# A change to a kernel

A Trainium2 kernel in Tile for eight cores. Each change is traced through the code before it is run; then its result is given, and at the end why.

## The inputs

From the reference program:

~~~python
D_MODEL = 1024
BATCH = 1
SEQ = 512
DEPTH = 2
DEC_BATCH = 1
DEC_SEQ = 1024
PAST_LEN = 128
HEAD_DIM = 64
GRID_W = 64
A_HEADS = 8
A_KV_HEADS = 2
A_ROPE_THETA = 10000.0
A_Q_BLOCK = 128
B_HEADS = 8
B_PATTERNS = ((128, 1), (512, 4), (2048, 16))
B_ROPE_THETA = 500000.0
B_ROPE_DIMS = HEAD_DIM // 4
B_Q_BLOCK = 64
C_HEADS = 12
C_WIN_H = 8
C_WIN_W = 16
D_GROUPS = 4
D_GROUP_DIM = 64
A_WIDTH = A_HEADS * HEAD_DIM
A_KV_WIDTH = A_KV_HEADS * HEAD_DIM
B_WIDTH = B_HEADS * HEAD_DIM
C_WIDTH = C_HEADS * HEAD_DIM
D_WIDTH = D_GROUPS * D_GROUP_DIM
AB_SPLITS = (A_WIDTH, A_KV_WIDTH, A_KV_WIDTH, A_WIDTH, B_WIDTH, B_WIDTH, B_WIDTH, B_WIDTH)
AB_IN = sum(AB_SPLITS)
AB_OUT = A_WIDTH + B_WIDTH
CD_SPLITS = (C_WIDTH, C_WIDTH, C_WIDTH, C_WIDTH, D_WIDTH, D_WIDTH)
CD_IN = sum(CD_SPLITS)
CD_OUT = C_WIDTH + D_WIDTH
N_EVEN = (DEPTH + 1) // 2
N_ODD = DEPTH // 2
EPS = 1e-6
NEG_INF = -1e30
kernel_name = 'hybrid_bidir_encoder_two_groups'
_drawn_inputs = setup_float32
def setup_float32(seed: int = 0) -> dict:
    key = jax.random.key(0)
    ks = jax.random.split(key, 16)
    f32 = jnp.float32
    d = D_MODEL
    return {
        'x_prompt': jax.random.normal(ks[0], (BATCH, SEQ, d), f32),
        'x_sample': jax.random.normal(ks[1], (DEC_BATCH, DEC_SEQ, d), f32),
        'c_prompt': jax.random.normal(ks[2], (BATCH, d), f32),
        'c_sample': jax.random.normal(ks[3], (DEC_BATCH, d), f32),
        'pre_g': 1.0 + 0.1 * jax.random.normal(ks[4], (DEPTH, d), f32),
        'post_g': 1.0 + 0.1 * jax.random.normal(ks[5], (DEPTH, d), f32),
        'ada_w': 0.3 * d ** -0.5 * jax.random.normal(ks[6], (DEPTH, d, 3 * d), f32),
        'ada_b': 0.01 * jax.random.normal(ks[7], (DEPTH, 3 * d), f32),
        'w_in_ab': d ** -0.5 * jax.random.normal(ks[8], (N_EVEN, d, AB_IN), f32),
        'w_out_ab': AB_OUT ** -0.5 * jax.random.normal(ks[9], (N_EVEN, AB_OUT, d), f32),
        'qn_a': 1.0 + 0.1 * jax.random.normal(ks[10], (N_EVEN, HEAD_DIM), f32),
        'kn_a': 1.0 + 0.1 * jax.random.normal(ks[11], (N_EVEN, HEAD_DIM), f32),
        'w_in_cd': d ** -0.5 * jax.random.normal(ks[12], (N_ODD, d, CD_IN), f32),
        'w_out_cd': CD_OUT ** -0.5 * jax.random.normal(ks[13], (N_ODD, CD_OUT, d), f32),
        'rpb_c': 0.1 * jax.random.normal(ks[14], (N_ODD, C_HEADS, 2 * C_WIN_H - 1, 2 * C_WIN_W - 1), f32),
        'lin_d': D_WIDTH ** -0.5 * jax.random.normal(ks[15], (N_ODD, D_WIDTH, D_WIDTH), f32),
    }
def setup_float32(seed=0):
    import zlib
    import numpy as np
    out = dict(_drawn_inputs(seed))
    spreads = {}
    factors = {'ada_b': 3.288, 'qn_a': 8.0, 'kn_a': 8.0, 'rpb_c': 8.0}
    for name, (base, spread) in spreads.items():
        noise = np.random.default_rng([zlib.crc32(name.encode()), seed]).standard_normal(out[name].shape)
        drawn = base * np.exp(spread * noise) if base else spread * noise
        out[name] = __import__('jax').numpy.asarray(drawn.astype(out[name].dtype))
    for name, factor in factors.items():
        out[name] = (out[name] * factor).astype(out[name].dtype)
    return out
def setup_inputs():
    return {k: jnp.asarray(v).astype(jnp.bfloat16) for k, v in setup_float32(0).items()}
~~~

## The kernel

This version passes the check below. Parts that the changes do not touch are left out, as marked.

~~~python
import math
import numpy as np
import ml_dtypes
from concourse import mybir
import concourse.bass as bass
BF = mybir.dt.bfloat16
F32 = mybir.dt.float32
AF = mybir.ActivationFunctionType
AX = mybir.AxisListType
OP = mybir.AluOpType
NEG = -1e30
EPS = 1e-6
G8 = [list(range(8))]
def input_shard_spec():
    return {
        "ada_w": (None, None, ("core_a", "core_b", "hbm")),
        "ada_b": (None, ("core_a", "core_b", "hbm")),
    }
def _bf(a):
    return np.ascontiguousarray(np.asarray(a, np.float64)).astype(np.float32).astype(ml_dtypes.bfloat16)
def _ln2_pair():
    best = None
    for ka in range(128):
        a = 1.0 + ka / 128.0
        b = float(_bf([math.log(2.0) / a])[0])
        e = abs(a * b - math.log(2.0))
        if best is None or e < best[0]:
            best = (e, a, b)
    return best[1], best[2]
def _consts():
    I = np.eye(128)
    J = I[::-1]
# ... lines 33 to 42 left out
    RA = np.zeros((64, 64))
# ... lines 44 to 46 left out
    RB = np.zeros((64, 64))
    for d in range(16):
        RB[(d + 8) % 16, d] = 1
    Z = np.zeros((64, 64))
# ... lines 51 to 53 left out
    C64 = np.cos(2 * np.pi * np.outer(k, k) / 64) / 8
    S64 = np.sin(2 * np.pi * np.outer(k, k) / 64) / 8
    c["C64"] = np.block([[C64, Z], [Z, C64]])
    c["S64"] = np.block([[S64, Z], [Z, S64]])
    p = np.arange(128)[:, None]
    f = np.arange(384)[None, :] - 64
    c["BM"] = np.where((f >= p) & (f <= p + 128), 0.0, NEG)
    def m23(R, ch):
        tq = 512 * ch + 4 * np.arange(128)
        tk = 4 * np.arange(16 * R)
        d = np.abs(tq[:, None] - tk[None, :])
        cnt = (d <= 256).astype(int) + (d % 16 == 0)
        return np.choose(cnt, [NEG, 0.0, lb])
    c["M23S"] = np.concatenate([m23(16, 0), m23(16, 1)], 1)
    c["M23P"] = m23(8, 0)
    pos = np.arange(1024)
    row, col = pos // 64, pos % 64
    inva = 10000.0 ** (-np.arange(0, 32, 2) / 32)
    invb = 500000.0 ** (-np.arange(0, 16, 2) / 16)
    cA = np.zeros((64, 1024)); sA = np.zeros((64, 1024))
    cB = np.ones((64, 1024)); sB = np.zeros((64, 1024))
    for d in range(64):
        ang = (row if d < 32 else col) * inva[d % 16]
        cA[d] = np.cos(ang)
        sA[d] = np.sin(ang) * (-1 if d % 32 < 16 else 1)
    for d in range(16):
        ang = pos * invb[d % 8]
        cB[d] = np.cos(ang)
        sB[d] = np.sin(ang) * (-1 if d < 8 else 1)
    c["COS1"] = np.concatenate([cA, cB]); c["SIN1"] = np.concatenate([sA, sB])
    c["COS2"] = np.concatenate([cB, cA]); c["SIN2"] = np.concatenate([sB, sA])
    def order(R):
        if R == 16:
            return [(i // 8, i % 8) for i in range(128)]
        return [((i % 64) // 8, 8 * (i // 64) + i % 8) for i in range(128)]
    def cmask(R):
        cb = 128 // R
        od = order(R)
        krev = np.array([od[127 - i][0] for i in range(128)])
        kcev = np.array([od[127 - i][1] for i in range(128)])
        out = []
        def blk(qb, kb, edge):
            ccols = []
            for qr, qc in od:
                r0 = min(max(qr - 4, 0), R - 8)
                rv = (krev >= r0) & (krev < r0 + 8)
                Q = qb * cb + qc
                K = kb * cb + kcev
                c0 = min(max(Q - 8, 0), 48) if edge else Q - 8
                cv = (K >= c0) & (K < c0 + 16)
                ccols.append(np.where(rv & cv, 0.0, NEG))
            return np.stack(ccols, 0)[::-1, ::-1]
        nb = 64 // cb
        std = [blk(100 + dlt, 100, False) for dlt in (1, 0, -1)]
        e0 = [blk(0, 0, True), blk(0, 1, True)]
        e1 = [blk(nb - 1, nb - 2, True), blk(nb - 1, nb - 1, True)]
        ng = np.full((128, 128), NEG)
        u1 = std + e0 + e1
        nl = nb // 2
        def loc(hi):
            o = []
            for q in range(nl):
                row = std
                if hi == 0 and q == 0:
                    row = [ng] + e0
                if hi == 1 and q == nl - 1:
                    row = e1 + [ng]
                o.append(row)
            if nl == 4:
                o = [o[0], o[1], o[3]]
            return [b for row in o for b in row]
        return np.concatenate(u1, 1), [np.concatenate(loc(h), 1) for h in range(2)]
    uS, lS = cmask(16)
    uP, lP = cmask(8)
    c["CM"] = np.concatenate([uP, uS], 1)
    c["CL"] = np.concatenate([np.concatenate([lP[h], lS[h]], 1) for h in range(2)], 0)
    return c
_C = _consts()
_FIRST = ["I", "ONE"]
_SMALL = ["O64", "R1", "NI", "IA", "BM", "M23S", "M23P", "J", "C64", "S64"]
_ROPE = ["COS1", "SIN1"]
def _dft():
    tS = np.array([w * 64 + r * 8 + c for r in range(8) for w in range(16) for c in range(8)])
    tP = np.array([w * 64 + r * 8 + c for r in range(8) for w in range(8) for c in range(8)])
    aS = 2 * np.pi * ((tS[:, None] * tS[None, :]) % 1024) / 1024
    aP = 2 * np.pi * ((tP[:, None] * tP[None, :]) % 512) / 512
    S = np.stack([np.cos(aS), -np.sin(aS)]) / 32.0
    P = np.stack([np.cos(aP), -np.sin(aP)]) / math.sqrt(512.0)
    return _bf(S), _bf(P)
def kernel(tc, ins, outs):
    nc = tc.nc
    V, A_, P_, T_, S_ = nc.vector, nc.scalar, nc.gpsimd, nc.tensor, nc.sync
    pid = nc.partition_id()
    hi = pid // 4
    lo4 = pid % 4
    from contextlib import ExitStack
    import itertools
    es = ExitStack()
    sb = es.enter_context(tc.tile_pool(name="sb", bufs=1))
    wk = es.enter_context(tc.tile_pool(name="wk", bufs=2))
    pp = es.enter_context(tc.tile_pool(name="pp", bufs=2, space=bass.MemoryType.PSUM))
    A_.preload_act_table_set("natural_log_exp_and_others")
    def after(ins_, dep):
        tc.add_manual_dep(ins_.ins, dep.ins.name, mybir.DependencyInfo(mybir.DependencyClass.Sync, mybir.DependencyReason.DATA),
                          reason="load order")
        return ins_
    def behind(ins_, dep):
        tc.add_manual_dep(ins_.ins, dep.ins.name, mybir.DependencyInfo(mybir.DependencyClass.NoSync, mybir.DependencyReason.DATA),
                          reason="issue order")
        return ins_
    ahead, lastmm = [None], [None]
    paced = []
    def pace(ins_):
        if len(paced) >= 2:
            after(ins_, paced[-2])
        paced.append(ins_)
        return ins_
    def ps_s():
        return pp.tile([128, 1024], F32, tag="s", name="ps_s")
    def ps_o():
        return pp.tile([128, 512], F32, tag="o", name="ps_o")
    def ps_p(dt=F32, n=512):
        return pp.tile([128, n], dt, tag="p", name="ps_p")
    def mm(out, l, r, st=True, sp=True, skip=False):
        lastmm[0] = T_.matmul(out, lhsT=l, rhs=r, start=st, stop=sp, skip_group_check=skip)
        if ahead[0] is not None:
            behind(lastmm[0], ahead[0])
        return lastmm[0]
    TK = (64, 128)
    NS = (512, 1024)
    XP = sb.tile([64, 1024], BF, tag="XP", name="XP")
    S_.dma_start(out=XP[:], in_=ins["x_prompt"][0].rearrange("(r c) d -> r c d", c=64)[:, bass.ds(pid * 8, 8), :])
    K = {}
    def load_consts(eng, names, nm):
        ws = [_C[k].shape[1] for k in names]
        d = nc.inline_tensor(_bf(np.concatenate([_C[k] for k in names], 1)), name="cst_" + nm)
        t = sb.tile([128, sum(ws)], BF, name="cst" + nm)
        i = eng.dma_start(out=t[:], in_=d[:, :])
        K["all_" + nm] = t
        o = 0
        for k, w in zip(names, ws):
            K[k] = t[:, o:o + w]
            o += w
        return i
    vc = sb.tile([16, 128], BF, name="vc")
    A_.dma_start(out=vc[0:8, :], in_=ins["c_prompt"][0].rearrange("(k p) -> k p", p=128))
    A_.dma_start(out=vc[8:16, :], in_=ins["c_sample"][0].rearrange("(k p) -> k p", p=128))
    load_consts(A_, _FIRST, "first")
    vr = sb.tile([38, 128], BF, name="vr")
    A_.dma_start(out=vr[32:38, :], in_=ins["ada_b"].rearrange("l (k p) -> (l k) p", p=128))
    A_.dma_start(out=vr[0:16, :], in_=ins["pre_g"].rearrange("l (k p) -> (l k) p", p=128))
    A_.dma_start(out=vr[16:32, :], in_=ins["post_g"].rearrange("l (k p) -> (l k) p", p=128))
    adwt = sb.tile([128, 2, 8, 384], BF, tag="DS", name="adwt")
    adw = [adwt[:, 0], adwt[:, 1]]
    S_.dma_start(out=adw[0], in_=ins["ada_w"][0].rearrange("(k p) c -> p k c", p=128))
    gq = sb.tile([128, 1], F32, name="gq")
    gk = sb.tile([128, 1], F32, name="gk")
    gqb = sb.tile([128, 1], BF, name="gqb")
    gkb = sb.tile([128, 1], BF, name="gkb")
    V.memset(gqb[:], 1.0)
    V.memset(gkb[:], 1.0)
    A_.dma_start(out=gqb[0:64, :], in_=ins["qn_a"][0].rearrange("(p o) -> p o", o=1))
    A_.dma_start(out=gkb[0:64, :], in_=ins["kn_a"][0].rearrange("(p o) -> p o", o=1))
    V.tensor_scalar(gq[:], gqb[:], 0.125, None, op0=OP.mult)
    V.tensor_copy(gk[:], gkb[:])
    epst = sb.tile([128, 1], F32, name="epst")
    V.memset(epst[:], EPS)
    epsq = sb.tile([128, 1], F32, name="epsq")
    V.memset(epsq[0:64], EPS)
    V.memset(epsq[64:128], 1.0)
    W0 = sb.tile([128, 8, 512], BF, tag="W", name="W0")
    wab = ins["w_in_ab"][0].rearrange("(k p) c -> p k c", p=128)
    offs = [(0, pid), (1280, pid), (512, hi), (1792, pid), (768, pid), (2816, pid), (640, hi), (2304, pid)]
    def load_w0(i):
        o, m = offs[i]
        return S_.dma_start(out=W0[:, :, i * 64:i * 64 + 64], in_=wab[:, :, bass.ds(m * 64 + o, 64)])
    load_w0(0)
    load_w0(1)
    XS = sb.tile([128, 1024], BF, tag="XS", name="XS")
    S_.dma_start(out=XS[:], in_=ins["x_sample"][0].rearrange("(r c) d -> r c d", c=64)[:, bass.ds(pid * 8, 8), :])
    X = (XP, XS)
    evP = sb.tile([128, 8, 512], BF, tag="evP", name="evP")
    evS = sb.tile([128, 2, 8, 512], BF, tag="evS", name="evS")
    def ag(dst, src, stream):
        with tc.collective(replica_groups=G8, shared_outs=[dst], sems=1, stream=stream) as cc:
            inc = cc.remote_dma_broadcast_einops(dst, src, remote_sem=cc.sems[0], repeat="R p f -> S p R f")
            cc.wait_inc(cc.sems[0], inc, acquire=[dst])
    def gather(s, xn):
        if s == 0:
            ag(evP[:], xn[:].rearrange("p k t -> p (k t)"), "P")
        else:
            for kh in range(2):
                ag(evS[:, kh], xn[:, 4 * kh:4 * kh + 4].rearrange("p k t -> p (k t)"), f"S{kh}")
    def hsrc(s, k, r=None):
        if s == 0:
            v = evP[:, :, k * 64:(k + 1) * 64]
        else:
            v = evS[:, k // 4, :, (k % 4) * 128:(k % 4 + 1) * 128]
        return v if r is None else v[:, r]
    pv = ps_p(BF, 1024)
    T_.transpose(pv[:, 0:16], vc[:], K["I"][0:16, 0:16])
    cx = sb.tile([128, 16], F32, name="cx")
    V.tensor_scalar(cx[:], pv[:, 0:16], -40.0, None, op0=OP.max)
    cs = sb.tile([128, 16], F32, name="cs")
    A_.activation(cs[:], cx[:], AF.Exp, scale=-1.0)
    V.tensor_scalar(cs[:], cs[:], 1.0, None, op0=OP.add)
    V.reciprocal(cs[:], cs[:])
    csl = sb.tile([128, 2, 8], BF, name="csl")
    V.tensor_tensor(csl[:].rearrange("p a b -> p (a b)"), cs[:], cx[:], op=OP.mult)
    pv = ps_p(BF, 1024)
    T_.transpose(pv[:, 0:38], vr[:], K["I"][0:38, 0:38])
    vec = sb.tile([128, 38], F32, name="vec")
    V.tensor_copy(vec[:], pv[:, 0:38])
    mods = []
    def mod_l(l):
        ps = ps_p()
        for b in range(3):
            for k in range(8):
                mm(ps[:, b * 2:b * 2 + 2], adw[l][:, k, b * 128:(b + 1) * 128], csl[:, :, k], k == 0, k == 7)
        mine = sb.tile([128, 3, 2], F32, name=f"mm{l}")
        V.tensor_tensor(mine[:], ps[:, 0:6].rearrange("p (b c) -> p b c", c=2),
                        vec[:, 32 + 3 * l:35 + 3 * l].unsqueeze(2).broadcast_to([128, 3, 2]), op=OP.add)
        allm = sb.tile([128, 8, 6], F32, name=f"ma{l}")
        ag(allm[:], mine[:].rearrange("p b c -> p (b c)"), "M")
        mv = allm[:].rearrange("p r (b c) -> p (r b) c", c=2)
        sh = mv[:, 0:8, :]
        Aw = sb.tile([128, 8, 2], F32, name=f"Aw{l}")
        V.tensor_scalar(Aw[:], mv[:, 8:16, :], 1.0, None, op0=OP.add)
        V.tensor_tensor(Aw[:], Aw[:], vec[:, 8 * l:8 + 8 * l].unsqueeze(2).broadcast_to([128, 8, 2]), op=OP.mult)
        Gw = sb.tile([128, 8, 2], F32, name=f"Gw{l}")
        V.tensor_tensor(Gw[:], mv[:, 16:24, :], vec[:, 16 + 8 * l:24 + 8 * l].unsqueeze(2).broadcast_to([128, 8, 2]), op=OP.mult)
        mods.append((sh, Aw, Gw))
    def rms_col(src, tk, nm):
        junk = wk.tile([128, 1024], BF, tag="sq", name="junk", bufs=1)
        ss = sb.tile([128, 1], F32, name=nm)
        A_.activation(junk[0:tk], src, AF.Square, accum_out=ss[0:tk])
        A_.activation(ss[0:tk], ss[0:tk], AF.Ln, bias=epst[0:tk], scale=1.0 / 1024)
        A_.activation(ss[0:tk], ss[0:tk], AF.Exp, scale=-0.5)
        return ss[0:tk]
    def flip(src, tk):
        pt = ps_p(BF, 1024)
        for k in range(8):
            t = T_.transpose(pt[:, k * tk:(k + 1) * tk], src[0:tk, k * 128:(k + 1) * 128], K["I"][0:tk, 0:tk])
            if ahead[0] is not None:
                behind(t, ahead[0])
        return pt
    def x_norm(s):
        tk = TK[s]
        ss = rms_col(X[s][:], tk, f"ss{s}")
        xh = wk.tile([128, 1024], BF, tag="pT", name="xh", bufs=3)
        V.tensor_scalar(xh[0:tk], X[s][:], ss, None, op0=OP.mult)
        return flip(xh, tk)
    def x_copy(s, pt):
        xn = wk.tile([128, 8, TK[s]], BF, tag=f"xn{s}", name="xn", bufs=1)
        cp = V.tensor_copy(xn[:], pt[:, 0:8 * TK[s]].rearrange("p (k t) -> p k t", k=8))
        return xn, cp
# ... lines 310 to 316 left out
    rope = sb.tile([128, 2, 1024], BF, tag="rope", name="rope")
    after(S_.dma_start(out=rope[:], in_=rope_d[:, :].rearrange("p (a b) -> p a b", a=2)), cpP)
# ... lines 319 to 327 left out
    def aug(nm, n, v):
        t = sb.tile([65, n], BF, name=nm)
        P_.memset(t[64:65, :], v)
        return t
# ... lines 332 to 335 left out
    VAB = [sb.tile([128, NS[s] // 128, 192], BF, tag=f"VAB{s}", name=f"VAB{s}") for s in range(2)]
    VN = [sb.tile([128, NS[s] // 128, 128], BF, tag=f"VN{s}", name=f"VN{s}") for s in range(2)]
# ... lines 338 to 340 left out
    gt = [sb.tile([128, NS[s]], BF, tag=f"gt{s}", name=f"gt{s}") for s in range(2)]
    def proj(rhs, W, col, m=128, n=512, po=ps_p):
        ps = po()
        for k in range(8):
            mm(ps[0:m, 0:n], W[:, k, col:col + m], rhs(k), k == 0, k == 7)
        return ps
    def gate_evac(ps, dst, m=128, n=512):
        gv = wk.tile([128, 512], BF, tag="gv", name="gv")
        V.tensor_scalar(gv[0:m, 0:n], ps, -40.0, None, op0=OP.max)
        ex = wk.tile([128, 512], F32, tag="t2", name="ex")
        A_.activation(ex[0:m, 0:n], gv[0:m, 0:n], AF.Exp, scale=-1.0)
        A_.activation(ex[0:m, 0:n], ex[0:m, 0:n], AF.Ln, bias=1.0)
        sg = wk.tile([128, 512], BF, tag="eg", name="sg")
        A_.activation(sg[0:m, 0:n], ex[0:m, 0:n], AF.Exp, scale=-1.0)
        P_.tensor_tensor(dst, gv[0:m, 0:n], sg[0:m, 0:n], op=OP.mult)
    hnP = sb.tile([128, 8, 512], BF, tag="WUU", name="hnP")
    hnS = sb.tile([128, 8, 1024], BF, tag="Wo1", name="hnS")
    def l0_h(s):
        sh, Aw, _ = mods[0]
        hn = hnP if s == 0 else hnS
        for k in range(8):
            o = hn[:, k, :].rearrange("p (w r c) -> p w r c", r=8, c=8)
            i = hsrc(s, k).rearrange("p r (w c) -> p w r c", c=8)
            if s == 1 and k in (2, 5):
                A_.activation(o, i, AF.Identity, bias=sh[:, k, s:s + 1], scale=Aw[:, k, s:s + 1])
            else:
                r = V.tensor_scalar(o, i, Aw[:, k, s:s + 1], sh[:, k, s:s + 1], op0=OP.mult, op1=OP.add)
        return r
    def weave(*gens):
        gens = [[w, g] for w, g in gens]
        while gens:
            for e in list(gens):
                for _ in range(e[0]):
                    try:
                        next(e[1])
                    except StopIteration:
                        gens.remove(e)
                        break
    def run(g):
        for _ in g:
            pass
    def l0_qk(c):
# ... lines 383 to 385 left out
        sl = slice(512 * h, 512 * h + 512)
        rhs = lambda k: hn[:, k, :]
        aux = []
        for i, (col, g) in enumerate(((0, gq), (128, gk))):
            ps = proj(rhs, W0, col)
            sq = wk.tile([128, 512], BF, tag="eg", name="sqq")
            A_.activation(sq[:], ps[:], AF.Square)
            qs = wk.tile([128, 512], BF, tag="qs", name="qs")
            V.tensor_scalar(qs[:], ps[:], g[:], None, op0=OP.mult)
            t1 = wk.tile([128, 512], F32, tag="t1", name="t1")
# ... lines 396 to 398 left out
        for i, (sq, qs, t1) in enumerate(aux):
# ... lines 400 to 404 left out
            rinv = wk.tile([128, 512], F32, tag="rq", name="rq", bufs=1)
            A_.activation(rinv[:], mq, AF.Ln, bias=epsq[:])
            A_.activation(rinv[:], rinv[:], AF.Exp, scale=-0.5)
            t2 = wk.tile([128, 512], F32, tag="t2", name="t2")
# ... lines 409 to 413 left out
    def l0_vg(c):
# ... lines 415 to 417 left out
        sl = slice(512 * h, 512 * h + 512)
        rhs = lambda k: hn[:, k, :]
        for q0 in range(0, 4, 2):
            pv_ = ps_p()
            for q in range(2):
                for k in range(8):
# ... lines 424 to 433 left out
    def rows_to(dst, mt, n0, n):
        for i in range(n):
            mm(dst[64:65, i * 128:(i + 1) * 128], mt[:, n0 + i:n0 + i + 1], K["NI"])
    def attnA_max(s):
        n = NS[s]
        nt = n // 128
        m = wk.tile([128, 8], BF, tag="mA", name="mA")
# ... lines 441 to 446 left out
        for b in range(n // 512):
            pr = ps_p()
            rows_to(pr, m, 4 * b, 4)
            A_.copy(qA[s][64:65, b * 512:(b + 1) * 512], pr[64:65, :])
        yield
    def attnA(s):
        n = NS[s]
        nt = n // 128
        os_ = [ps_o() for _ in range(n // 512)]
        for t in range(nt):
            c, q = t // 4, t % 4
# ... lines 458 to 460 left out
            pT = wk.tile([128, 1024], BF, tag="pT", name="pT", bufs=3)
# ... lines 462 to 467 left out
    r1row = sb.tile([65, 1024], BF, tag="r1row", name="r1row")
    def attnB_parts(s):
        n = NS[s]
        R = n // 64
        nt = n // 128
        nh = n // 512
        m1 = wk.tile([128, 8], BF, tag="mB1", name="mB1")
        m2 = wk.tile([128, 8], BF, tag="mB2", name="mB2")
        q_, k_ = qB[s], kB[s]
        W = 16 * R
        def win(j):
            w = min(max(2 * j - 1, 0), R - 4)
            return w * 64, (w - (2 * j - 1)) * 64 + 64
        def cls(t, q, g=None):
            return t[:, q:n:4] if g is None else t[:, 512 * g + q:512 * g + 512:4]
        mk = (lambda c: K["M23S"][:, c * 256:(c + 1) * 256]) if s == 1 else (lambda c: K["M23P"])
        for g in range(nh):
            ps = ps_s()
            for jj in range(4):
                j = 4 * g + jj
                w, bo = win(j)
                o = ps[:, jj * 256:(jj + 1) * 256]
                mm(o, q_[:, 128 * j:128 * j + 128], k_[:, w:w + 256], True, False)
                mm(o, K["I"], K["BM"][:, bo:bo + 256], False, True)
            V.reduce_max(m1[:, 4 * g:4 * g + 4], ps[:].rearrange("p (a b) -> p a b", a=4), axis=AX.X)
            yield
            ps = ps_s()
            for q in range(4):
                o = ps[:, q * W:(q + 1) * W]
                mm(o, cls(q_, q, g), cls(k_, q), True, False)
                mm(o, K["IA"], mk(g), False, True)
            V.reduce_max(m2[:, 4 * g:4 * g + 4], ps[:, 0:4 * W].rearrange("p (a b) -> p a b", a=4), axis=AX.X)
            yield
        for g in range(nh):
            pr = ps_p()
            rows_to(pr, m1, 4 * g, 4)
            A_.copy(r1row[64:65, g * 512:(g + 1) * 512], pr[64:65, :])
            pr = ps_p()
            rows_to(pr, m2, 4 * g, 4)
            qv = q_[64:65, g * 512:(g + 1) * 512].rearrange("p (i q) -> p q i", q=4)
            V.tensor_tensor(qv, pr[64:65, :].rearrange("p (q i) -> p q i", q=4),
                            r1row[64:65, g * 512:(g + 1) * 512].rearrange("p (i q) -> p q i", q=4), op=OP.min)
        yield "max"
        os_ = [ps_o() for _ in range(nh)]
        first = [True] * nh
        for g in range(nh):
            ps = ps_s()
            for q in range(4):
                o = ps[:, q * W:(q + 1) * W]
                mm(o, cls(k_, q, g), cls(q_, q), True, False)
                mm(o, K["IA"], mk(g), False, True)
            pT = wk.tile([128, 1024], BF, tag="pT", name="pT", bufs=3)
            A_.activation(pT[:, 0:4 * W], ps[:, 0:4 * W], AF.Exp)
            for q in range(4):
                for b in range(nh):
                    mm(os_[b][:, q:512:4], VAB[s][:, 4 * g + q, 64:192], pT[:, q * W + b * 128:q * W + b * 128 + 128],
                       first[b], False, True)
                    first[b] = False
            yield
        for g in range(nh):
            ps = ps_s()
            for jj in range(4):
                j = 4 * g + jj
                w, bo = win(j)
                o = ps[:, jj * 256:(jj + 1) * 256]
                mm(o, k_[:, 128 * j:128 * j + 128], q_[:, w:w + 256], True, False)
                mm(o, K["I"], K["BM"][:, bo:bo + 256], False, True)
            pT = wk.tile([128, 1024], BF, tag="pT", name="pT", bufs=3)
            A_.activation(pT[:], ps[:], AF.Exp)
            for jj in range(4):
                j = 4 * g + jj
                w, _ = win(j)
                for b in range(nh):
# ... lines 541 to 544 left out
                    mm(os_[b][:, x0 - 512 * b:x1_ - 512 * b], VN[s][:, j, :],
                       pT[:, jj * 256 + x0 - w:jj * 256 + x1_ - w], False, last, True)
            yield
        stash(s, os_, 64)
        yield
    def upto_max(g):
        for v in g:
            if v == "max":
                return
            yield
    stg = [(sb.tile([128, NS[s]], BF, tag=f"rd{s}", name=f"rd{s}"), sb.tile([128, NS[s]], BF, tag=f"ot{s}", name=f"ot{s}")) for s in range(2)]
    def stash(s, os_, lo):
        rd, ot = stg[s]
        for b, o in enumerate(os_):
            sl = slice(b * 512, (b + 1) * 512)
            ld = wk.tile([128, 512], F32, tag="t1", name="ld")
            A_.activation(ld[lo:lo + 64], o[64 - lo:128 - lo, :], AF.Ln)
            V.tensor_tensor(ot[lo:lo + 64, sl], o[lo:lo + 64, :], gt[s][lo:lo + 64, sl], op=OP.mult)
            A_.activation(rd[lo:lo + 64, sl], ld[lo:lo + 64], AF.Exp, scale=-1.0)
    def mix0(s):
        rd, ot = stg[s]
        mt = sb.tile([128, 8, TK[s]], BF, tag=f"mx{s}", name=f"mx{s}")
        for b in range(NS[s] // 512):
            sl = slice(b * 512, (b + 1) * 512)
            V.tensor_tensor(mt[:, :, b * 64:(b + 1) * 64].rearrange("p r (w c) -> p w r c", c=8),
                            ot[:, sl].rearrange("p (w r c) -> p w r c", r=8, w=8),
                            rd[:, sl].rearrange("p (w r c) -> p w r c", r=8, w=8), op=OP.mult)
        return mt
    def a2a(pairs, stream):
        with tc.collective(replica_groups=G8, shared_outs=[d for d, _ in pairs], sems=len(pairs), stream=stream) as cc:
            incs = [cc.remote_dma_broadcast_einops(d, s_, remote_sem=cc.sems[i], rearrange="R P S F -> S P R F")
                    for i, (d, s_) in enumerate(pairs)]
            for i, (d, _) in enumerate(pairs):
                cc.wait_inc(cc.sems[i], incs[i], acquire=[d])
    Wo0 = sb.tile([128, 8, 1024], BF, tag="Wo0", name="Wo0")
    x1t = [sb.tile([TK[s], 1024], BF, name=f"x1t{s}") for s in range(2)]
    Gb = {}
    def gate_rows(l):
        gw = wk.tile([128, 2, 8], BF, tag="gw", name="gw")
        V.tensor_copy(gw[:], mods[l][2][:].rearrange("p k s -> p s k"))
        pg = ps_p(BF, 1024)
        T_.transpose(pg[0:16, 0:128], gw[:].rearrange("p s k -> p (s k)"), K["I"])
        gr = wk.tile([16, 128], BF, tag="eg", name="gr")
        V.tensor_copy(gr[:], pg[0:16, 0:128])
        scr = nc.dram_tensor(f"gate_scr{l}", [2, 1024], BF, kind="Internal")
        S_.dma_start(out=scr[:, :].rearrange("s (k p) -> (s k) p", p=128), in_=gr[:])
        for s in range(2):
            g = sb.tile([128, 1024], BF, tag=f"Gb{s}", name=f"Gb{l}{s}")
            S_.dma_start(out=g[:], in_=scr[s:s + 1, :].broadcast_to([128, 1024]))
            Gb[l, s] = g
    def out_norm(l, s, lhs, W, res, dst, psum=None):
        tk = TK[s]
        psum = psum or ps_o
        y = [psum(), psum()]
        for dh in range(2):
            for i in range(4):
                mm(y[dh][0:tk], lhs(i), W[:, i, dh * 512:(dh + 1) * 512], i == 0, False)
            yield
        for dh in range(2):
            for i in range(4, 8):
                mm(y[dh][0:tk], lhs(i), W[:, i, dh * 512:(dh + 1) * 512], False, i == 7)
            yield
        junk = wk.tile([128, 1024], BF, tag="sq", name="junk", bufs=1)
        yg = wk.tile([128, 1024], BF, tag="z", name="yg", bufs=1)
        s2 = sb.tile([128, 2], F32, name=f"so{l}{s}")
        ss = s2[0:tk, 0:1]
        for b in range(2):
            b0, b1 = slice(512 * b, 512 * b + 512), slice(512 - 512 * b, 1024 - 512 * b)
            A_.activation(junk[0:tk, b0], y[b][0:tk], AF.Square, accum_out=s2[0:tk, b:b + 1])
            V.tensor_tensor(yg[0:tk, b1], y[1 - b][0:tk], Gb[l, s][0:tk, b1], op=OP.mult)
        yield
        V.tensor_tensor(ss, s2[0:tk, 0:1], s2[0:tk, 1:2], op=OP.add)
        A_.activation(ss, ss, AF.Ln, bias=epst[0:tk], scale=1.0 / 1024)
        A_.activation(ss, ss, AF.Exp, scale=-0.5)
        for dh in range(2):
            sl = slice(512 * dh, 512 * dh + 512)
            V.scalar_tensor_tensor(dst[0:tk, sl], yg[0:tk, sl], ss, res[0:tk, sl], op0=OP.mult, op1=OP.add)
            yield dh
    def l0_out(s, mt):
        tk = TK[s]
        rc = sb.tile([128, 8, tk], BF, tag=f"rc{s}", name=f"rc{s}")
        a2a([(rc[:], mt[:])], "PS"[s] + "a")
        yield
        sh1, Aw1, _ = mods[1]
        on = out_norm(0, s, lambda i: rc[:, i, :], Wo0, X[s], x1t[s])
        for _ in range(4):
            next(on)
        yield
        next(on)
        yield
        run(on)
        ss = rms_col(x1t[s][:], tk, f"sn{s}")
        xh = wk.tile([128, 1024], BF, tag="sq", name="xh", bufs=1)
        V.tensor_scalar(xh[0:tk], x1t[s][:], ss, None, op0=OP.mult)
        yield
        pt = flip(xh, tk)
        h = wk.tile([128, 8, tk], BF, tag=f"xn{s}", name="h", bufs=1)
# ... lines 642 to 650 left out
    xnS, cpS = x_copy(1, ptS)
    behind(cpS, hP)
    gather(1, xnS)
    prj = l0_qk(0)
    next(prj)
    next(prj)
    vgp = l0_vg(0)
    weave((1, prj), (1, vgp))
    mark0 = lastmm[0]
    l0_h(1)
    after(S_.dma_start(out=adw[1], in_=ins["ada_w"][1].rearrange("(k p) c -> p k c", p=128)), mark0)
    for half in range(2):
        after(S_.dma_start(out=Wo0[64 * half:64 * half + 64],
                           in_=ins["w_out_ab"][0, 512 * half:512 * half + 512, :].rearrange("(r p) d -> p r d", p=64)), mark0)
    bP, bS = attnB_parts(0), attnB_parts(1)
    def seqn(*gens):
        for g in gens:
            yield from g
    weave((1, seqn(l0_qk(1), l0_qk(2))), (1, seqn(attnA_max(0), upto_max(bP))))
    mark1 = lastmm[0]
    gate_rows(0)
    mod_l(1)
    aM = attnA_max(1)
    weave((1, itertools.islice(aM, 8)), (1, seqn(l0_vg(1), l0_vg(2))), (2, seqn(attnA(0), bP)))
    mark2 = lastmm[0]
    mtP = mix0(0)
    hdone = [None]
    outP = l0_out(0, mtP)
    next(outP)
    bM = upto_max(bS)
    next(bM)
    ahead[0] = lastmm[0]
    next(outP)
    ahead[0] = lastmm[0]
    run(aM)
    next(bM)
    ahead[0] = lastmm[0]
    next(bM)
    next(outP)
    run(bM)
    W1 = sb.tile([128, 8, 704], BF, tag="W1", name="W1")
    wcd = ins["w_in_cd"][0].rearrange("(k p) c -> p k c", p=128)
# ... lines 693 to 695 left out
        pace(after(S_.dma_start(out=W1[:, :, i * 64:i * 64 + 64], in_=wcd[:, :, bass.ds(o, 64)]), mark0))
    WUU = sb.tile([128, 2, 2048], BF, tag="WUU", name="WUU")
    WU = WUU[:, 0].rearrange("p (k c) -> p k c", k=8)
    pace(after(S_.dma_start(out=WU, in_=wcd[:, :, 3072:3328]), mark1))
    LIN = sb.tile([128, 2, 64], BF, name="LIN")
    after(S_.dma_start(out=LIN[:], in_=ins["lin_d"][0].rearrange("(t p) e -> p t e", p=128)[:, :, bass.ds(lo4 * 64, 64)]), mark1)
    seld = nc.inline_tensor(np.array([[1, 0]] * 4 + [[0, 1]] * 4, np.float32), name="cst_sel")
    selt = sb.tile([128, 2], F32, name="selt")
# ... lines 704 to 708 left out
    TB = []
    def tables(u):
        rp = sb.tile([1, 15, 31], BF, name=f"rp{u}")
        hsel = pid if u == 0 else lo4 + 8
        after(S_.dma_start(out=rp[:], in_=ins["rpb_c"][0, bass.ds(hsel, 1)]), mark1)
        pad = sb.tile([1, 15, 64], BF, tag="Tt", name=f"pad{u}")
        P_.memset(pad[:], 0.0)
        P_.tensor_copy(pad[:, :, 0:31], rp[:])
        scr = nc.dram_tensor(f"rpb_scr{u}", [36 * 64], BF, kind="Internal")
        scv = scr[:].rearrange("(o f) -> o f", o=1)
        after(S_.dma_start(out=scv[:, 0:512], in_=zer_d[:, 0:512]), mark1)
        after(S_.dma_start(out=scv[:, 1472:2304], in_=zer_d[:, 0:832]), mark1)
        S_.dma_start(out=scv[:, 512:1472], in_=pad[:].rearrange("o a b -> o (a b)"))
        tb = []
        for s in range(2):
            R = 8 if s == 0 else 16
            gpb = 128 // R // 8
            T = sb.tile([128, R * 64], BF, tag="Tt", name=f"T{u}{s}")
# ... lines 727 to 731 left out
            if u == 0:
                B = sb.tile([128, 896], BF, name=f"TB{u}{s}")
                after(S_.dma_start(out=B[:], in_=cm_d[:, s * 896:(s + 1) * 896]), mark1)
                order = (0, 1, 2, 1, 2, 0, 1)
            else:
                w0, w1 = ((0, 768), (768, 1920))[s]
                B = sb.tile([128, w1 - w0], BF, name=f"TB{u}{s}")
                after(S_.dma_start(out=B[:], in_=cl_d[bass.ds(hi * 128, 128), w0:w1]), mark1)
                order = (0, 1, 2) * (2 if s == 0 else 3)
            Tv = T[:].rearrange("p (w g c) -> p g w c", g=8, c=8)
            for i, d in enumerate(order):
                sl = slice(i * 128, i * 128 + 128)
                tt = P_.tensor_tensor(B[:, sl].rearrange("p (g w c) -> p g w c", w=R, c=8), Tv[:, d * gpb:(d + 1) * gpb],
                                 B[:, sl].rearrange("p (g w c) -> p g w c", w=R, c=8), op=OP.add)
                if hdone[0] is not None:
                    behind(tt, hdone[0])
            tb.append(B)
        TB.append(tb)
# ... lines 750 to 753 left out
    DS = sb.tile([128, 2, 8, 512], BF, tag="DS", name="DS")
    DP = sb.tile([128, 2, 4, 256], BF, tag="rope", name="DP")
    for a in range(2):
        pace(after(S_.dma_start(out=DP[:, a], in_=dP_d[a * 512:(a + 1) * 512, bass.ds(hi * 256, 256)].rearrange("(k p) f -> p k f", p=128)), mark2))
        for b in range(0, 8, 4):
            pace(after(S_.dma_start(out=DS[:, a, b:b + 4], in_=dS_d[a * 1024 + b * 128:a * 1024 + (b + 4) * 128, bass.ds(hi * 512, 512)].rearrange("(k p) f -> p k f", p=128)), mark2))
    Wo1 = sb.tile([128, 8, 1024], BF, tag="Wo1", name="Wo1")
    wout1 = ins["w_out_cd"][0]
    for b in range(0, 4, 2):
        pace(after(S_.dma_start(out=Wo1[:, b:b + 2], in_=wout1[128 * b:128 * b + 256, :].rearrange("(i p) d -> p i d", p=128)), mark2))
    pace(after(S_.dma_start(out=Wo1[0:64, 4:8], in_=wout1[768:1024, :].rearrange("(i p) d -> p i d", p=64)), mark2))
    pace(after(S_.dma_start(out=Wo1[64:128, 4:8], in_=wout1[512:768, :].rearrange("(i p) d -> p i d", p=64)), mark2))
    def fuse_lin():
        pm = ps_p()
        for t in range(2):
            mm(pm[:, t * 128:t * 128 + 64], K["C64"], LIN[:, t, :])
            mm(pm[:, t * 128 + 64:t * 128 + 128], K["S64"], LIN[:, t, :])
        MF = sb.tile([128, 2, 128], BF, name="MF")
        V.tensor_copy(MF[:].rearrange("p a b -> p (a b)"), pm[:, 0:256])
        WUT = WUU[:, 1].rearrange("p (t d) -> p t d", t=2)
        for t in range(2):
            pu = ps_p(BF, 1024)
            for k in range(8):
                T_.transpose(pu[:, k * 128:(k + 1) * 128], WU[:, k, t * 128:(t + 1) * 128], K["I"])
            V.tensor_copy(WUT[:, t], pu[:])
            yield
        for hh in range(2):
            pw = ps_p()
            for kk in range(4):
                k = 4 * hh + kk
# ... lines 784 to 787 left out
    aS = attnA(1)
    next(aS)
    next(aS)
    next(outP)
    next(aS)
    next(aS)
    next(aS)
    ahead[0] = lastmm[0]
    run(outP)
    tables(1)
    weave((2, aS), (1, fuse_lin()))
    run(bS)
    mtS = mix0(1)
    VL, VM = [None, None], [None, None]
    def l1_vtiles(s):
        nb = NS[s] // 128
        VL[s] = sb.tile([128, nb, 320], BF, tag=f"VAB{s}", name=f"VL{s}")
        VM[s] = sb.tile([128, nb // 2, 128], BF, tag=f"VN{s}", name=f"VM{s}")
        P_.memset(VL[s][:, :, 64:128], 1.0)
        P_.memset(VM[s][:, :, 0:64], 1.0)
    g1t = [sb.tile([64, NS[s]], BF, tag=f"rd{s}", name=f"g1t{s}") for s in range(2)]
    g2t = [None, None]
    def back(t):
        return t.rearrange("p (b t) -> p b t", t=128)[:, :, ::-1]
    def l1_project(s):
# ... lines 813 to 818 left out
        nr = 512 // tk
        rhsb = [lambda k, b=b: hsrc(s, k)[:, b * nr:(b + 1) * nr] for b in range(n // 512)]
        nb = n // 512
        pA, pB = ps_s(), ps_s()
# ... lines 823 to 834 left out
        for b in range(n // 512):
# ... lines 836 to 850 left out
            yield
        rhs = lambda k: hsrc(s, k)[:, bass.ds(hi * 4, 4)]
        ps = proj(rhs, W1, 256, 64, half, ps_o if s else ps_p)
        V.tensor_scalar(back(q2[0:64, 0:half]), ps[0:64, 0:half].rearrange("p (b t) -> p b t", t=128), 0.125, None, op0=OP.mult)
        yield
    def l1_gates(s):
        half = NS[s] // 2
        rhs = lambda k: hsrc(s, k)[:, bass.ds(hi * 4, 4)]
        g2t[s] = sb.tile([128, half], BF, tag=f"gt{s}", name=f"g2t{s}")
        uf[s] = sb.tile([128, 8, TK[s]], BF, tag=f"ot{s}", name=f"uf{s}")
        P_.memset(uf[s][:], 0.0)
        gate_evac(proj(rhs, W1, 320, 128, half)[:, 0:half], g2t[s][:], 128, half)
        yield
    def v_evac(s, i0, ni, pv_):
        V.tensor_copy(VL[s][:, i0:i0 + ni, 0:64], pv_[:, :, 0:64])
        A_.copy(VL[s][:, i0:i0 + ni, 128:320], pv_[:, :, 64:256])
    def l1_values(s):
        nb = NS[s] // 128
        l1_vtiles(s)
        if s == 1:
            for i0 in range(0, nb, 2):
                p = ps_p()
                for i in range(2):
                    for k in range(8):
                        mm(p[:, i * 256:(i + 1) * 256], hsrc(1, k, i0 + i), W1[:, k, 448:704], k == 0, k == 7)
                v_evac(s, i0, 2, p[:].rearrange("p (i f) -> p i f", i=2))
                yield
        else:
            vz = []
            for j in range(2):
                ps = proj(lambda k: hsrc(0, k), W1, 448 + 128 * j)
                t = wk.tile([128, 512], BF, tag="qs", name="vz")
                (A_.copy if j else V.tensor_copy)(t[:], ps[:])
                vz.append(t)
                yield
            p = ps_p(BF, 1024)
            for i in range(4):
                for j in range(2):
                    w = T_.transpose(p[:, i * 256 + j * 128:i * 256 + j * 128 + 128], vz[j][:, i * 128:(i + 1) * 128], K["I"])
                    if ahead[0] is not None:
                        behind(w, ahead[0])
            v_evac(s, 0, 4, p[:].rearrange("p (i f) -> p i f", i=4))
        hb = nb // 2
        vm = VM[s][:, :, 64:128]
        V.tensor_scalar(vm, VL[s][:, 0:hb, 128:192], sel, None, op0=OP.mult)
        V.scalar_tensor_tensor(vm, VL[s][:, hb:nb, 128:192], nsel, vm, op0=OP.mult, op1=OP.add)
        yield
    def attnC_max(q, k, qn, kn, nbr, bias, vt, po, sc):
        m = wk.tile([128, 8], BF, tag="mA", name="mA")
        for r in range(qn):
            ks = nbr(r)
            ps = ps_s()
            nk = len(ks)
            mm(ps[:, 0:128 * nk], q[:, r * 128:(r + 1) * 128], k[:, ks[0] * 128:(ks[0] + nk) * 128])
            B, x = bias(r, ks[0])
            V.tensor_tensor_reduce(out=ps[:, 0:128 * nk], in0=ps[:, 0:128 * nk], in1=B[:, x * 128:(x + nk) * 128],
                                   scale=1.0, scalar=-3e38, op0=OP.add, op1=OP.max, accum_out=m[:, r:r + 1])
            yield
        for b in range(0, qn, 4):
            w = min(4, qn - b)
            pr = ps_p()
            rows_to(pr, m, b, w)
            A_.copy(q[64:65, b * 128:(b + w) * 128], pr[64:65, 0:w * 128])
        yield
    def attnC(q, k, qn, kn, nbr, bias, vt, po, sc):
        os_ = [(po(), min(512, qn * 128 - 512 * b)) for b in range((qn * 128 + 511) // 512)]
        pTs = {}
        def pvq(r):
            o = os_[r // 4][0][:, (r % 4) * 128:(r % 4 + 1) * 128]
            ks = nbr(r)
            for i, kb in enumerate(ks):
                pT, q0, off = pTs[kb]
                mm(o, vt(kb), pT[:, off + (r - q0) * 128:off + (r - q0 + 1) * 128], i == 0, i == len(ks) - 1)
        wid = [128 * sum(kb in nbr(r) for r in range(qn)) for kb in range(kn)]
        groups, kb = [], 0
        while kb < kn:
            two = kb + 1 < kn and (sc is ps_s or wid[kb] + wid[kb + 1] <= 512)
            groups.append([kb, kb + 1] if two else [kb])
            kb += len(groups[-1])
        done = 0
        for grp in groups:
            ps = sc()
            w0 = wid[grp[0]]
            base = 512 - w0 if sc is ps_s else 0
            tot = sum(wid[kb] for kb in grp)
            pT = wk.tile([128, 768], BF, tag="pT", name="pC", bufs=3)
            for j, kb in enumerate(grp):
                qs = [r for r in range(qn) if kb in nbr(r)]
                nq = len(qs)
                o = ps[:, base + j * w0:base + j * w0 + 128 * nq]
                mm(o, k[:, kb * 128:(kb + 1) * 128], back(q[:, qs[0] * 128:(qs[0] + nq) * 128]), True, False, True)
                for i, r in enumerate(qs):
                    B, x = bias(r, kb)
                    mm(o[:, i * 128:(i + 1) * 128], B[:, x * 128:(x + 1) * 128], K["J"], False, True, True)
                pTs[kb] = (pT, qs[0], j * w0)
            A_.activation(pT[:, 0:tot], ps[:, base:base + tot], AF.Exp)
            while done < qn and nbr(done)[-1] < grp[0]:
                pvq(done)
                done += 1
            yield
        while done < qn:
            pvq(done)
            done += 1
        return os_
    def attn1(s):
        nb = NS[s] // 128
        B = TB[0][s]
        def bias(qb, kb):
            if qb == 0:
                return B, 3 + kb
            if qb == nb - 1:
                return B, 5 + kb - (nb - 2)
            return B, kb - qb + 1
        return (qA[s], kA[s], nb, nb, lambda r: [j for j in (r - 1, r, r + 1) if 0 <= j < nb], bias,
                lambda kb: VL[s][:, kb, 0:128], ps_o, ps_s if s else ps_p)
    def attn2(s):
        nl = NS[s] // 256
        B = TB[1][s]
        def bias(q, kb):
            row = q if s == 0 else (0, 1, 1, 2)[q]
            return B, 3 * row + kb - q
        def vt(kb):
            if kb == 0:
                return VL[s][:, nl - 1, 64:192]
            if kb == nl + 1:
                return VL[s][:, nl, 64:192]
            return VM[s][:, kb - 1, :]
        return qB[s], kB[s], nl, nl + 2, lambda r: [r, r + 1, r + 2], bias, vt, ps_p if s else ps_o, ps_s if s else ps_p
    def fourier(s):
        D = DP if s == 0 else DS
        nb = NS[s] // 128
        half = NS[s] // 2
        o = ps_p()
        for r in range(nb):
            for a in range(2):
                mm(o[0:64, 0:half], VL[s][:, r, 192 + a * 64:256 + a * 64], D[:, a, r, :],
                   r == 0 and a == 0, r == nb - 1 and a == 1)
            yield
        return o
    def l1_attn1(s):
        tk = TK[s]
        os1 = yield from attnC(*attn1(s))
        mt1 = sb.tile([64, 8, tk], BF, tag=f"mx{s}", name=f"m1{s}")
        m1f = mt1[:].rearrange("p r t -> p (r t)")
        for b, (o, w) in enumerate(os1):
            sl = slice(b * 512, b * 512 + w)
            lt = wk.tile([64, 512], F32, tag="t1", name="lt")
            A_.activation(lt[:, 0:w], o[64:128, 0:w], AF.Ln)
            t = wk.tile([64, 512], BF, tag="qs", name="t")
            V.tensor_tensor(t[:, 0:w], o[0:64, 0:w], g1t[s][:, sl], op=OP.mult)
            e = wk.tile([64, 512], BF, tag="eg", name="e")
            A_.activation(e[:, 0:w], lt[:, 0:w], AF.Exp, scale=-1.0)
            V.tensor_tensor(m1f[:, sl], t[:, 0:w], e[:, 0:w], op=OP.mult)
        rc1 = sb.tile([64, 8, tk], BF, tag=f"rc{s}", name=f"rd{s}")
        a2a([(rc1[:], mt1[:])], "PS"[s] + "b")
        rca[s] = sb.tile([128, 8, tk], BF, tag=f"rca{s}", name=f"rca{s}")
        V.tensor_copy(rca[s][0:64, 0:4], rc1[:, 0::2])
        P_.tensor_copy(rca[s][64:128, 0:4], rc1[:, 1::2])
        yield
    rca = [None, None]
    def l1_fourier(s):
        half = NS[s] // 2
        od = yield from fourier(s)
        V.tensor_tensor(uf[s][0:64, bass.ds(hi * 4, 4)].rearrange("p r t -> p (r t)"), od[0:64, 0:half], g2t[s][0:64, :], op=OP.mult)
        yield
    uf = [None, None]
    def l1_attn2(s):
        n = NS[s]
        half = n // 2
        tk = TK[s]
        os2 = yield from attnC(*attn2(s))
        o2 = os2[0][0]
        lt = wk.tile([128, 512], F32, tag="t1", name="lt")
        t = wk.tile([128, 512], BF, tag="qs", name="t")
        e = wk.tile([128, 512], BF, tag="eg", name="e")
        A_.activation(lt[64:128, 0:half], o2[0:64, 0:half], AF.Ln)
        V.tensor_tensor(t[64:128, 0:half], o2[64:128, 0:half], g2t[s][64:128, :], op=OP.mult)
        A_.activation(e[64:128, 0:half], lt[64:128, 0:half], AF.Exp, scale=-1.0)
        mt2 = uf[s]
        V.tensor_tensor(mt2[64:128, bass.ds(hi * 4, 4)].rearrange("p r t -> p (r t)"), t[64:128, 0:half], e[64:128, 0:half], op=OP.mult)
        yield "mixed"
        rc2 = sb.tile([128, 8, tk], BF, tag=f"re{s}", name=f"re{s}")
        a2a([(rc2[:], mt2[:])], "PS"[s] + "c")
        V.tensor_tensor(rca[s][:, 4:8], rc2[:, 0:4], rc2[:, 4:8], op=OP.add)
        yield
    def l1_out(s):
        tk = TK[s]
        fm = wk.tile([128, 1024], BF, tag="pT", name="fm", bufs=3)
        if s == 0:
            fin = [sb.tile([tk, 8, 512], BF, tag=t, name="fin0" + t) for t in ("evP", "WUU")]
        else:
            f1 = sb.tile([tk, 2, 8, 512], BF, tag="evS", name="fin1")
            fin = [f1[:, 0], f1[:, 1]]
        dv = outs[s][0].rearrange("(w c) d -> w c d", c=64)
        on = out_norm(1, s, lambda i: rca[s][:, i, :], Wo1, x1t[s], fm)
        for _ in range(5):
            next(on)
            yield
        for dh in on:
            sl = slice(512 * dh, 512 * dh + 512)
            ag(fin[dh][:], fm[0:tk, sl], f"{'PS'[s]}{dh}f")
            for r in range(8):
                eng = S_ if s == 0 or r % 2 == 0 else A_
                eng.dma_start(out=dv[:, r * 8:r * 8 + 8, sl], in_=fin[dh][:, r, :])
    outS = l0_out(1, mtS)
    next(outS)
    prP, vP = l1_project(0), l1_values(0)
    next(prP)
    ahead[0] = lastmm[0]
    next(outS)
    ahead[0] = lastmm[0]
    next(outS)
    next(outS)
    run(prP)
    next(vP)
    ahead[0] = lastmm[0]
    run(outS)
    ahead[0] = lastmm[0]
    run(vP)
    run(attnC_max(*attn1(0)))
    run(attnC_max(*attn2(0)))
    run(l1_gates(0))
    gate_rows(1)
    pa = seqn(l1_attn1(0), l1_fourier(0), l1_attn2(0))
    next(pa)
    for _ in l1_project(1):
        ahead[0] = lastmm[0]
        for _ in range(2):
            next(pa, None)
    run(pa)
    weave((2, attnC_max(*attn1(1))), (1, seqn(l1_gates(1), l1_values(1))), (1, l1_out(0)))
    a1, a2 = l1_attn1(1), l1_attn2(1)
    weave((1, attnC_max(*attn2(1))), (1, itertools.islice(a1, 5)))
    weave((1, a1), (1, itertools.takewhile(lambda v: v != "mixed", a2)))
    run(l1_fourier(1))
    run(a2)
    run(l1_out(1))
    es.close()
~~~

## The check

Each version is built for the chip and then run in the instruction-level simulator with its race detector on. The run must end, and the outputs must be finite and agree with the reference within bounds. A version can fail by a data race, a semaphore race, a deadlock, NaN or inf, wrong values, a read of memory that it has not written, or a refusal by the build. The simulator fills memory that was never written with NaN and refuses most reads of bytes that still belong to an earlier tile. Tile gives a tile its slot at its first write; tiles of one tag take their slots in the order in which the code first writes them, while other ready work may be reordered; a deadlock over slots is found when the kernel is built.

## Change 1, to the kernel above

~~~diff
--- before.py
+++ after.py
@@ -161,7 +161,7 @@
         tc.add_manual_dep(ins_.ins, dep.ins.name, mybir.DependencyInfo(mybir.DependencyClass.NoSync, mybir.DependencyReason.DATA),
                           reason="issue order")
         return ins_
-    ahead, lastmm = [None], [None]
+    ahead, lastmm, strict = [None], [None], [False]
     paced = []
     def pace(ins_):
         if len(paced) >= 2:
@@ -175,8 +175,11 @@
     def ps_p(dt=F32, n=512):
         return pp.tile([128, n], dt, tag="p", name="ps_p")
     def mm(out, l, r, st=True, sp=True, skip=False):
+        prev = lastmm[0]
         lastmm[0] = T_.matmul(out, lhsT=l, rhs=r, start=st, stop=sp, skip_group_check=skip)
-        if ahead[0] is not None:
+        if strict[0]:
+            behind(lastmm[0], prev)
+        elif ahead[0] is not None:
             behind(lastmm[0], ahead[0])
         return lastmm[0]
     TK = (64, 128)
@@ -1042,7 +1045,7 @@
             f1 = sb.tile([tk, 2, 8, 512], BF, tag="evS", name="fin1")
             fin = [f1[:, 0], f1[:, 1]]
         dv = outs[s][0].rearrange("(w c) d -> w c d", c=64)
-        on = out_norm(1, s, lambda i: rca[s][:, i, :], Wo1, x1t[s], fm)
+        on = out_norm(1, s, lambda i: rca[s][:, i, :], Wo1, x1t[s], fm, ps_o if s else ps_p)
         for _ in range(5):
             next(on)
             yield
@@ -1077,12 +1080,19 @@
         ahead[0] = lastmm[0]
         for _ in range(2):
             next(pa, None)
+    strict[0] = True
+    def turns(order, **gens):
+        for nm in order.split():
+            next(gens[nm], None)
+    m1, vv, gg = attnC_max(*attn1(1)), l1_values(1), l1_gates(1)
+    turns("p m m v p m m v p m m g p m m v p v r p", p=pa, m=m1, v=vv, g=gg, r=m1)
     run(pa)
-    weave((2, attnC_max(*attn1(1))), (1, seqn(l1_gates(1), l1_values(1))), (1, l1_out(0)))
-    a1, a2 = l1_attn1(1), l1_attn2(1)
-    weave((1, attnC_max(*attn2(1))), (1, itertools.islice(a1, 5)))
-    weave((1, a1), (1, itertools.takewhile(lambda v: v != "mixed", a2)))
-    run(l1_fourier(1))
+    run(vv)
+    run(m1)
+    a1, a2, m2, po, ff = l1_attn1(1), l1_attn2(1), attnC_max(*attn2(1)), l1_out(0), l1_fourier(1)
+    turns("a m m a m m m o a o a o o o a b f f b f f f b f f f b", a=a1, b=a2, m=m2, o=po, f=ff)
+    run(po)
+    run(ff)
     run(a2)
     run(l1_out(1))
     es.close()
~~~

### Trace

**1. Hunks.**
- (a) Adds `strict = [False]`.
- (b) In `mm`, once strict is set, each matmul gets a NoSync edge to the previous `mm` instead of to `ahead[0]`.
- (c) `l1_out(0)` takes `y` from PSUM tag `p` instead of `o`. `l1_out(1)` keeps `o`.
- (d) The two weaves and the three runs at the end become two `turns` lists plus runs. This touches PSUM tags `s`, `o`, `p`, SBUF tags `pT`, `sq`, `z`, and the order of the collectives "Pc", "Sb", "P0f"/"P1f", "Sc".

**2. The strict edge.** `prev = lastmm[0]` is read before it is overwritten. Many matmuls precede strict mode, so it is never None. Each edge points backward in program order on one engine, so the edges alone form no cycle. A cycle would need a matmul waiting on a slot whose release needs a later matmul. The tags therefore have to be walked. `T_.transpose` does not pass through `mm`, but nothing emitted after `strict[0] = True` transposes: `l1_values(1)` takes the `s == 1` branch, and `gate_rows(1)` precedes it.

**3. PSUM total.** `s` is 2 × 2 banks, `o` is 2 and `p` is 2, which makes 8. `ps_p()` gives [128,512] fp32, one bank, so `y[dh][0:64]` fits as before. Both tags are PSUM tiles of the same shape, so VectorE and ScalarE read them legally.

**4. How far `pa` is when strict starts.** For s=0, `wid` in attn1 is 256, 384, 384, 256. No pair fits 512, so `attnC` has 4 yields and `l1_attn1` 5. `fourier(0)` gives 4 and the evacuation 1. attn2(0) has widths 128, 256, 256, 128, hence groups [0,1] and [2,3]: 2 yields, then "mixed", then the last. The total is 14. Part of `l1_project` is left out. Two loop yields and the final one are visible, so at least 1+2·3 = 7 steps are taken, leaving `fourier(0)` after r=1 or `pa` further on.

**5. Tag `p` through the first list.** Can the `fourier(0)` accumulator block the others?
- On the count of 7 steps, p1 does r=2 in its bank. `v` for i0=0 uses the other slot and is evacuated by `v_evac`, which needs no later matmul.
- On that count p2 does r=3, and `v` for i0=2 rotates that slot.
- On that count p3 evacuates the accumulator. `g` takes a slot.
- On that count p4 and p5 write attn2(0) scores, which the exponentials release. `v` falls after p4 and again after p5.
- `r`, the ninth step of `m1`, writes two `pr` tiles in turn, each freed by `A_.copy`.
- On that count p6 first writes `os_` in `pvq`. That tile was only named at p4, and a slot comes with the first write. Its readers are emitted in the same step.

At no point are two unreleased `p` tiles awaiting matmuls behind a third. If unseen yields put `pa` two steps further on, the same pattern holds earlier, and `next(..., None)` tolerates exhaustion.

**6. Bank sharing of open accumulations.** Between `fourier(0)` steps other groups issue start matmuls. The Trainium skill says a `first_mm` clears bits over the whole 2 KiB bank in the quadrants it writes. The accumulator owns its bank, so its bits survive. `y[0]` and `y[1]` are likewise separate banks.

**7. Step counts and producers.** The first list has eight `m` before `r`: `attnC_max` with qn=8 has exactly 8 score yields, then the row step. Four `v` cover i0=0,2,4,6. `run(vv)` writes `VM[1]`, and `g` sets `uf[1]` and `g2t[1]`. All are emitted before `a1`, `a2` and `ff` run. `m1` has written its maximum row into `qA[1][64:65]` before the first `a`. In the second list five `m` finish attn2(1), row included, before the first `b`.

**8. `l1_out(0)` in the second list.** `out_norm` yields once per half and `dh`: two, two, then one after the squares, so 5 in all. The list has five `o`. o1 first writes `y[0]`, o2 `y[1]`; o3 and o4 finish them; o5 reads both. Between o1 and o5 only `a` steps intervene, using `ps_s` and `ps_o`. The fifth `m`, which uses `ps_p`, precedes o1, and the first `f` follows o5. Thus no `p` tile is asked for while both are held. `rca[0][:, 4:8]`, read from o3 on, is written by `pa`, in `run(pa)` at the latest. PE may wait there for "Pc", whose inputs come only from earlier matmuls on every core.

**9. Tag `o`.** attn1(1) holds both tiles until its fifth `a`: the remaining `pvq` and the ScalarE and VectorE readers. attn2(1) has 6 kb, three groups, and first writes its `o` tile at b3, since nbr(0)[-1]=2 is below 4 only there. That is after a5. With `y` of `l1_out(0)` now in `p`, a third `o` demand during attn1(1) is absent. `l1_out(1)` takes two after `run(a2)`.

**10. Tag `pT`, three slots.** Does `fm` compete with attention? It is named at o1 but first written by `scalar_tensor_tensor` in `run(po)`, after b4. In attn1(1), group 2 coexists with groups 0 and 1. `pvq(1)` and `pvq(2)` use only kb 0 to 3, so on PE they need only the scores of group 2 issued, and they free group 0 for group 3. Strict order does not place them behind the group 3 scores. In attn2(1), `pvq(0)` and `pvq(1)` likewise use kb 0 to 3. Three slots suffice. `junk` and `yg` (bufs 1) have no other writer until `l1_out(1)`.

**11. Fourier and "Sc".** Eight `f` give the eight yields of `fourier(1)`. `run(po)` issues no matmul. `run(ff)` evacuates into `uf[1][0:64]`. b4 stops at "mixed" after writing `uf[1][64:128]`, and `run(a2)` then sends all 128 partitions. Both halves precede the send in program order, so Tile sees the producers.

**12. Collectives and names.** "Sb" now precedes "P0f"/"P1f". Every core runs the same program, the stream names "Sb", "P0f" and "P1f" are distinct, and no sent tile depends on a later collective. The `evP`/`WUU` tags of `fin` have their printed readers earlier. New names `po`, `m1`, `m2`, `ff` shadow only locals or parameters inside functions. No new SBUF tile is added, so space is unchanged. Left-out lines of `attnC_max` do not arise, since it is printed whole; those of `l1_project` were met in step 5 only by trying `pa` two steps further on.

**13. Weighing.** The riskiest new access is `y` of `l1_out(0)` in tag `p` under a fixed matmul order. It is closed by the list placing the last `m` before o1 and the first `f` after o5. The residual risk is a build-time slot or collective cycle through unseen lines. The forecast is that the check will be passed.

Verdict before the run: it passes the check (chance of passing: 84 in 100).

### Result

The version passed the check.

## Why change 1 passed

A near version deadlocked:

~~~text
concourse.bass_interp.DeadlockException: Deadlock detected!
Tile ps_o_1949 (needed by I-1977, InstMatmult from kernel.py::179) is waiting for a slot of tag 'o' of pool 'pp' (bufs=2); all of that tag's slots are held by ps_o_1907, ps_o_1948.
If the tiles on a line above must be live at the same time, raise bufs= for their tag or give some of them another tag.
Core 0, ins I-1978, InstMatmult from kernel.py::179 deadlocked waiting for instruction I-1977, InstMatmult from kernel.py::179 to start in instruction I-1978
Core 0, ins I-1979, InstMatmult from kernel.py::179 deadlocked waiting for instruction I-1978, InstMatmult from kernel.py::179 to start in instruction I-1979
[cut]
~~~

From that version to this one:

~~~diff
--- before.py
+++ after.py
@@ -1046,5 +1046,5 @@
             fin = [f1[:, 0], f1[:, 1]]
         dv = outs[s][0].rearrange("(w c) d -> w c d", c=64)
-        on = out_norm(1, s, lambda i: rca[s][:, i, :], Wo1, x1t[s], fm)
+        on = out_norm(1, s, lambda i: rca[s][:, i, :], Wo1, x1t[s], fm, ps_o if s else ps_p)
         for _ in range(5):
             next(on)
@@ -1091,5 +1091,5 @@
     run(m1)
     a1, a2, m2, po, ff = l1_attn1(1), l1_attn2(1), attnC_max(*attn2(1)), l1_out(0), l1_fourier(1)
-    turns("a m m a m m o a m o a o a b o b o f f b f f f b f f f f f", a=a1, b=a2, m=m2, o=po, f=ff)
+    turns("a m m a m m m o a o a o o o a b f f b f f f b f f f b", a=a1, b=a2, m=m2, o=po, f=ff)
     run(po)
     run(ff)
~~~

The place most likely to break is tag `o` of pool `pp`, with `bufs=2`, while `l1_attn1(1)` runs. Its `os_` is two tiles: `pvq(0)` first writes one in the second `a`, and `pvq(4)` first writes the other in the fourth. The first is read only in the epilogue of the fifth `a`.

`l1_out(0)` starts between those steps. In the near version its `y` also came from `ps_o`: its first `o` put `y[0]` in the second slot, and its second `o` asked for a third. `y[0]` is released only after the squares of the fifth `o`. `behind(lastmm[0], prev)` keeps the later `pvq` matmuls and the second half of `y[0]` behind the blocked one, so neither slot can be released.

The message says this: `ps_o_1949` waits, `ps_o_1907` and `ps_o_1948` hold, and I-1978 waits for I-1977. They fit `y[1]`, `os_[0]` and `y[0]`: if tiles and instructions share one count, `os_[0]` at 1907 puts `y[0]` and `y[1]` at 1948 and 1949 and the first matmul of `y[1]` at 1977.

`ps_o if s else ps_p` takes `y` out of that tag. The `turns` list then opens no other `p` tile between the first and fifth `o`, and the first `f` comes after. attn2(1) takes its tile from `p` too (`ps_p if s else ps_o`) and first writes it in the third `b`, when the `fourier(1)` accumulator holds the other slot and `y` has been released. The rule, two slots filled at first write, comes from the code, the check's text and the message.

On a chip. No chip run of this version is shown, and a pass in the simulator leaves that open.

The trace in hindsight. Step 9 decided it: with `y` in `p`, no third `o` tile is wanted during attn1(1). Step 9 is false where it gives attn2(1) an `o` tile: `attn2` returns `ps_p if s else ps_o`, so from the third `b` to the fourth that tile and the `fourier(1)` accumulator fill both `p` slots, which no step checked. Step 5 likewise puts `os_` of attn2(0) into its walk of `p`, though that tile comes from `ps_o`. Step 8's "5 in all" leaves out the two `yield dh` of `out_norm`, which `run(po)` takes. Step 1 is false where it says "The two weaves and the three runs at the end become": the diff removes three `weave` calls and one run, `run(l1_fourier(1))`, while `run(pa)`, `run(a2)` and `run(l1_out(1))` stay.

Step 4 rested on the left-out lines of `l1_project`, and step 5 met this by trying a later start for `pa`. The pass settles the doubt left in step 13, a slot or collective cycle through unseen lines, for the checker.

Step 13 credits the list for `p`. The near list with `ps_p` would also seem to fit, as its fifth `m` takes one `pr` tile beside `y[0]`: not run.

To carry over. When matmuls are chained in emission order, walk each PSUM tag through the interleaving by first write and last read, and check that no step needs a slot whose release waits for a later matmul in the chain.
